# A change to a kernel

A Trainium2 kernel in raw Bass. Each change is traced through the code before it is run; then its result is given, and at the end why.

## The reference

~~~python
import jax, jax.numpy as jnp
from jax import lax
import numpy as np
D_MODEL = 2048
BATCH = 1
SEQ = 512
DEPTH = 1
CHUNK = 64
HEAD_DIM = 64
EPS = 1e-5
A_Q_HEADS = 16
A_KV_HEADS = 4
A_GROUP = A_Q_HEADS // A_KV_HEADS
A_WINDOW = 128
A_PREV_CHUNKS = A_WINDOW // CHUNK - 1
A_WIDTH = A_Q_HEADS * HEAD_DIM
A_KV_WIDTH = A_KV_HEADS * HEAD_DIM
B_HEADS = 16
B_PREV_CHUNKS = 8
B_REL_CLIP = 256
B_WIDTH = B_HEADS * HEAD_DIM
IN_WIDTH = A_WIDTH + 2 * A_KV_WIDTH + 3 * B_WIDTH
D_FF = 4 * D_MODEL
NEG_INF = -1e30
kernel_name = "gated_chunk_hybrid_swa_relbias_encoder"
def rms_norm(x, g):
    xf = x.astype(jnp.float32)
    y = xf * lax.rsqrt(jnp.mean(xf * xf, axis=-1, keepdims=True) + EPS)
    return (y * g.astype(jnp.float32)).astype(x.dtype)
def gather_band(k, n_prev):
    b, s, h, d = k.shape
    nc = s // CHUNK
    kc = k.reshape(b, nc, CHUNK, h, d)
    kp = jnp.pad(kc, ((0, 0), (n_prev, 0), (0, 0), (0, 0), (0, 0)))
    band = jnp.stack([kp[:, j:j + nc] for j in range(n_prev + 1)], axis=2)
    return band.reshape(b, nc, (n_prev + 1) * CHUNK, h, d)
def band_valid(nc, n_prev):
    c = np.arange(nc)[:, None]
    j = np.arange((n_prev + 1) * CHUNK)[None, :]
    return jnp.asarray(c - n_prev + j // CHUNK >= 0)
def band_rel(n_prev):
    i = np.arange(CHUNK)[:, None]
    j = np.arange((n_prev + 1) * CHUNK)[None, :]
    return n_prev * CHUNK + i - j
def chunk_band_attention(q, k, v, n_prev, bias, sinks):
    b, s, hk, g, dh = q.shape
    nc = s // CHUNK
    kw = (n_prev + 1) * CHUNK
    qc = q.reshape(b, nc, CHUNK, hk, g, dh)
    kb = gather_band(k, n_prev)
    vb = gather_band(v, n_prev)
    sc = jnp.einsum('bnqhgd,bnkhd->bnhgqk', qc, kb).astype(jnp.float32) * (dh ** -0.5) + bias
    valid = band_valid(nc, n_prev)[None, :, None, None, None, :]
    sc = jnp.where(valid, sc, NEG_INF)
    if sinks is not None:
        sink = jnp.broadcast_to(sinks.astype(jnp.float32)[None, None, :, :, None, None],
                                sc.shape[:-1] + (1,))
        p = jax.nn.softmax(jnp.concatenate([sc, sink], axis=-1), axis=-1)[..., :kw]
    else:
        p = jax.nn.softmax(sc, axis=-1)
    o = jnp.einsum('bnhgqk,bnkhd->bnqhgd', p.astype(v.dtype), vb)
    return o.reshape(b, s, hk * g * dh)
def alibi_bias():
    slopes = (2.0 ** (-8.0 * np.arange(1, A_Q_HEADS + 1) / A_Q_HEADS)).astype(np.float32)
    dist = np.abs(band_rel(A_PREV_CHUNKS)).astype(np.float32)
    bias = -slopes.reshape(A_KV_HEADS, A_GROUP)[:, :, None, None] * dist[None, None]
    return jnp.asarray(bias)
def rel_pos_bias(table):
    idx = np.clip(band_rel(B_PREV_CHUNKS), -B_REL_CLIP, B_REL_CLIP) + B_REL_CLIP
    return table.astype(jnp.float32)[:, idx][:, None]
def setup_inputs(seed: int = 0) -> dict:
    key = jax.random.key(seed)
    ks = jax.random.split(key, 16)
    f32 = jnp.float32
    def w(k, shape, fan_in):
        return jax.random.normal(k, shape, f32) * (fan_in ** -0.5)
    return {
        "x": jax.random.normal(ks[0], (BATCH, SEQ, D_MODEL), f32),
        "norm_mix_g": 1.0 + 0.05 * jax.random.normal(ks[1], (DEPTH, D_MODEL), f32),
        "w_in": w(ks[2], (DEPTH, D_MODEL, IN_WIDTH), D_MODEL),
        "a_sinks": 0.5 * jax.random.normal(ks[3], (DEPTH, A_KV_HEADS, A_GROUP), f32),
        "b_rel_bias": 0.1 * jax.random.normal(ks[4], (DEPTH, B_HEADS, 2 * B_REL_CLIP + 1), f32),
        "w_branch_a": w(ks[5], (DEPTH, A_WIDTH, D_MODEL), A_WIDTH),
        "w_branch_b": w(ks[6], (DEPTH, B_WIDTH, D_MODEL), B_WIDTH),
        "w_gate": w(ks[7], (DEPTH, D_MODEL, 2 * D_MODEL), D_MODEL),
        "w_out": w(ks[8], (DEPTH, D_MODEL, D_MODEL), D_MODEL),
        "norm_mlp_g": 1.0 + 0.05 * jax.random.normal(ks[9], (DEPTH, D_MODEL), f32),
        "w_mlp_in": w(ks[10], (DEPTH, D_MODEL, D_FF), D_MODEL),
        "w_mlp_out": w(ks[11], (DEPTH, D_FF, D_MODEL), D_FF),
        "norm_final_g": 1.0 + 0.05 * jax.random.normal(ks[12], (D_MODEL,), f32),
    }
def reference(x, norm_mix_g, w_in, a_sinks, b_rel_bias, w_branch_a, w_branch_b, w_gate,
              w_out, norm_mlp_g, w_mlp_in, w_mlp_out, norm_final_g):
    b, s, _ = x.shape
    bias_a = alibi_bias()
    h = x
    for l in range(DEPTH):
        xn = rms_norm(h, norm_mix_g[l])
        proj = xn @ w_in[l]
        o1 = A_WIDTH
        o2 = o1 + A_KV_WIDTH
        o3 = o2 + A_KV_WIDTH
        o4 = o3 + B_WIDTH
        o5 = o4 + B_WIDTH
        q_a = proj[..., :o1].reshape(b, s, A_KV_HEADS, A_GROUP, HEAD_DIM)
        k_a = proj[..., o1:o2].reshape(b, s, A_KV_HEADS, HEAD_DIM)
        v_a = proj[..., o2:o3].reshape(b, s, A_KV_HEADS, HEAD_DIM)
        q_b = proj[..., o3:o4].reshape(b, s, B_HEADS, 1, HEAD_DIM)
        k_b = proj[..., o4:o5].reshape(b, s, B_HEADS, HEAD_DIM)
        v_b = proj[..., o5:].reshape(b, s, B_HEADS, HEAD_DIM)
        att_a = chunk_band_attention(q_a, k_a, v_a, A_PREV_CHUNKS, bias_a, a_sinks[l])
        att_b = chunk_band_attention(q_b, k_b, v_b, B_PREV_CHUNKS,
                                     rel_pos_bias(b_rel_bias[l]), None)
        y_a = att_a @ w_branch_a[l]
        y_b = att_b @ w_branch_b[l]
        gates = jax.nn.sigmoid(xn @ w_gate[l])
        merged = gates[..., :D_MODEL] * y_a + gates[..., D_MODEL:] * y_b
        h = h + merged @ w_out[l]
        hn = rms_norm(h, norm_mlp_g[l])
        u = jnp.square(jax.nn.relu(hn @ w_mlp_in[l]))
        h = h + u @ w_mlp_out[l]
    return rms_norm(h, norm_final_g)
_drawn_inputs = setup_inputs
def setup_inputs(seed=0):
    import zlib
    import numpy as np
    out = dict(_drawn_inputs(seed))
    spreads = {}
    factors = {'norm_mix_g': 4.055, 'a_sinks': 52.776, 'b_rel_bias': 8.0, 'norm_mlp_g': 2.921}
    for name, (base, spread) in spreads.items():
        noise = np.random.default_rng([zlib.crc32(name.encode()), seed]).standard_normal(out[name].shape)
        drawn = base * np.exp(spread * noise) if base else spread * noise
        out[name] = __import__('jax').numpy.asarray(drawn.astype(out[name].dtype))
    for name, factor in factors.items():
        out[name] = (out[name] * factor).astype(out[name].dtype)
    return out
~~~

## The kernel

This version passes the check below. Parts that the changes do not touch are left out, as marked.

~~~python
from contextlib import ExitStack
import numpy as np
import concourse.bass as bass
from concourse import mybir
F32 = mybir.dt.float32
F32R = mybir.dt.float32r
ALU = mybir.AluOpType
ACT = mybir.ActivationFunctionType
AX = mybir.AxisListType
P = 128
D = 2048
SEQ = 512
CHUNK = 64
DH = 64
A_HEADS, A_KV, B_HEADS = 16, 4, 16
HEADS = A_HEADS + B_HEADS
A_WIDTH, A_KVW, B_WIDTH = A_HEADS * DH, A_KV * DH, B_HEADS * DH
REL = 256
D_FF = 4 * D
# ... lines 20 to 22 left out
KB = D // P
TT = SEQ // P
CB = 256
KU = 4
QC = 512
LAND, SPLIT = 4, 2
FC = D_FF // D
# ... lines 30 to 36 stand in the diff
COL0 = {("q", "a"): 0, ("k", "a"): A_WIDTH, ("v", "a"): A_WIDTH + A_KVW,
        ("q", "b"): A_WIDTH + 2 * A_KVW, ("k", "b"): A_WIDTH + 2 * A_KVW + B_WIDTH,
        ("v", "b"): A_WIDTH + 2 * A_KVW + 2 * B_WIDTH}
UNITS1 = KU * len(BLOCKS)
# ... lines 41 to 50 left out
def head_tiles(h):
    out, at = [], 0
    for t in range(TT):
        first = max(0, t - 1) if h < A_HEADS else 0
        n = (t - first + 1) * P
        if h < A_HEADS:
            bank, col = ((4, 0), (4, P), (5, 0), (5, 2 * P))[t]
        else:
            bank, col = ((4, 0), (4, P), (5, 0), (6, 0))[t]
# ... lines 60 to 63 left out
    tiles = head_tiles(h)
    return max(i for i in range(TT) if tiles[i][2] == tiles[t][2]) + 1
PV_BANK = 7
PROBS = sum(n for _, n, _, _, _ in head_tiles(HEADS - 1))
def build(nc, x, norm_mix_g, w_in, a_sinks, b_rel_bias, w_branch_a, w_branch_b, w_gate, w_out,
# ... lines 69 to 71 left out
    out_tiles = out[0].rearrange("(t p) d -> p t d", p=P)
# ... lines 73 to 75 left out
    wout, wup, wdown = rows(w_out), rows(w_mlp_in), rows(w_mlp_out)
    with ExitStack() as ctx:
        def sb(name, shape, dt=F32, into=ctx):
            return into.enter_context(nc.sbuf_tensor(name, shape, dt))
        def sem(name):
            return ctx.enter_context(nc.semaphore(name))
        bank = ctx.enter_context(nc.psum_tensor("bank", [P, 8, 512], F32))
# ... lines 83 to 86 left out
        xn_hi = sb("xn_hi", [P, KB, SEQ], F32R)
        xn_lo = sb("xn_lo", [P, KB, SEQ], F32R)
        side = sb("side", [P, 4096])
# ... lines 90 to 92 left out
        stat = sb("stat", [P, 6, TT])
# ... lines 94 to 110 left out
        at_hi = sb("at_hi", [P, KB, SEQ], F32R)
        at_lo = sb("at_lo", [P, KB, SEQ], F32R)
        gain_row = sb("gain_row", [P, D])
        x_tok = stream[:].rearrange("p (t d) -> p t d", t=TT)
# ... lines 115 to 117 left out
        h_norm = side[:].rearrange("p (s d) -> p s d", s=2)
        first_gain = side[:, 0:D]
# ... lines 120 to 134 left out
        var_ready = sem("var_ready")
        root_ready = sem("root_ready")
        rms_ready = sem("rms_ready")
        normed = sem("normed")
        turned = sem("turned")
        turned_hi = sem("turned_hi")
        turned_lo = sem("turned_lo")
# ... lines 142 to 144 left out
        unit_used = sem("unit_used")
# ... lines 146 to 170 left out
        gain2_landed = sem("gain2_landed")
        gain3_landed = sem("gain3_landed")
        tile_done = sem("tile_done")
        tile_added = sem("tile_added")
# ... lines 175 to 178 left out
        final_ready = sem("final_ready")
        stored = sem("stored")
        B2 = UNITS1 // 4
# ... lines 182 to 190 stand in the diff
        @block.sync
        def _(sp):
            def load(b, u, src, width):
                s = u % LAND
                if not (isinstance(b, int) and b == 0):
                    sp.wait_ge(unit_lo, 4 * b + (u - LAND + 1))
                dst = landing[:, s, :].rearrange("p (k n) -> p k n", n=width)
                sp.dma_start(dst, src).then_inc(unit_landed[s], 16)
# ... lines 199 to 201 left out
            def strip(h):
                if h >= 2:
                    sp.wait_ge(biased, TT * (h - 1))
                if h < A_HEADS:
                    sp.dma_start(strips[:, h % 2, 0:2 * P], alibi_in[h]).then_inc(strip_landed[h % 2], 16)
                else:
                    if h == A_HEADS:
                        sp.wait_ge(rel_stored, 16)
                    row = bass.AP(rel_rows.tensor, (h - A_HEADS) * REL_ROW, [[1, P], [1, STRIP]])
                    sp.dma_start(strips[:, h % 2, :], row).then_inc(strip_landed[h % 2], 16)
            for t in range(TT):
                sp.dma_start(x_tok[:, t, :], x_tiles[:, t, :]).then_inc(x_landed[t], 16)
                if t == 0:
                    sp.dma_start(first_gain, norm_mix_g[0:1, :].partition_broadcast(P)).then_inc(gain1_landed, 16)
            n = 0
            for c, (kind, mixer, i) in enumerate(BLOCKS):
# ... lines 218 to 221 left out
                for u in range(KU):
                    load(c, u, w[:, KU * u:KU * (u + 1), col:col + CB], CB)
                    if c == 0 and u == 0:
                        sp.wait_ge(rel_extended, 1)
                        sp.dma_start(rel_rows, rel_table).then_inc(rel_stored, 16)
# ... lines 227 to 236 left out
            with sp.Fori(0, LOOP2) as i:
                for j in range(2):
                    b = i * PER2 + (B2 + 3 * j)
                    load_branches(b, i * 2 + j)
                    load_block(b + 1, wga, i * (2 * CB) + (2 + j) * CB)
# ... lines 242 to 250 stand in the diff
                                sp.wait_ge(merged, NBR)
                            else:
                                sp.wait_ge(tile_added, TT * (r - 1))
                            sp.dma_start(x_again[:, r % 2], x_tiles[:, :, r * QC:(r + 1) * QC])\
                                .then_inc(x2_landed[r % 2], 16)
                    if q == 0 and u == 6:
                        sp.dma_start(gain_row[:], norm_mlp_g[0:1, :].partition_broadcast(P))\
                            .then_inc(gain2_landed, 16)
# ... lines 259 to 261 left out
            def load_down(b, k):
                for q in range(4):
                    for u in range(8):
# ... lines 265 to 281 stand in the diff
                s = u % SPLIT
                act.wait_ge(unit_landed[u % LAND], 16 * b + 16)
# ... lines 284 to 295 stand in the diff
                pair = bank[:, 2 * (c % 2):2 * (c % 2) + 2, :]
                if kind == "g":
# ... lines 298 to 302 left out
                if kind == "q":
# ... lines 304 to 306 left out
                    if mixer == "a":
                        r = (i % 2) * DH
                        for hh in range(4):
                            src = bank[(hh % 2) * DH:(hh % 2 + 1) * DH, 2 * (c % 2) + hh // 2, :]
                            ins = nc.scalar.activation(q_hi[r:r + DH, hh, :], src, ACT.Copy, scale=DH ** -0.5)
                    else:
                        ins = nc.scalar.activation(q_hi[:, 2 * (i % 2):2 * (i % 2) + 2, :], pair, ACT.Copy,
                                                   scale=DH ** -0.5)
                elif kind == "k":
                    if mixer == "b" and i:
                        act.wait_ge(scores_done, A_HEADS + 4 * (i - 1))
                    ins = nc.scalar.activation(k_hi[:, slot_of(mixer, i)], pair, ACT.Copy)
# ... lines 319 to 360 left out
            def root(t):
                act.wait_ge(var_ready, t + 1)
                nc.scalar.activation(stat[:, 2, t:t + 1], stat[:, 1, t:t + 1], ACT.Sqrt).then_inc(root_ready, 1)
# ... lines 364 to 374 stand in the diff
            split(B2, 0)
            stage(UNITS1 - 2)
# ... lines 377 to 388 left out
            def gates(b, u, s, m, nb):
                act.wait_ge(unit_used, 4 * b + (u + 1))
# ... lines 391 to 421 left out
            merged_part(2)
            for u in range(4):
                split(B2_END + 1, u)
                merged_part(3 + u)
            def sum_squares(q, t):
                nc.scalar.activation(at_hi[:, TT * q + t, :], x_tok[:, t, q * QC:(q + 1) * QC], ACT.Square,
                                     accum_out=squares[:, t, q:q + 1]).then_inc(squared, 1)
            def out_quarter(b, first_tile, prev, extra=None):
                for u in range(8):
                    split(b + u // 4, u % 4)
                    if u == 1 and extra is not None:
                        extra()
                    if u == 2 and prev is not None:
# ... lines 435 to 452 stand in the diff
                                     ACT.Relu).then_inc(relu_done, 1)
                act.wait_ge(sq_done, count + 1)
                nc.scalar.activation(xn_hi[:, 2 * j:2 * j + 2, :].rearrange("p b n -> p (b n)"), relu_sq, ACT.Copy)\
                    .then_inc(hidden_hi, 1)
            def up(b, count, started):
                for j in range(CB_CHUNK):
                    for u in range(4):
                        if j or u > 1 or not started:
                            split(b + j, u)
                        if u == 1 and j:
                            hidden(b + j - 1, j - 1, count + (j - 1))
            def down(b, count):
                for q in range(4):
                    for u in range(8):
                        split(b + 2 * q + u // 4, u % 4)
                        if q == 0 and u == 1:
                            hidden(b - 1, CB_CHUNK - 1, count + (CB_CHUNK - 1))
            up(B4, 0, True)
            with act.Fori(0, FC - 1) as f:
                down(f * 16 + (B4 + 8), f * CB_CHUNK)
# ... lines 473 to 492 stand in the diff
            def step(ins):
                steps[0] += 1
                ins.then_inc(stat_step, 1)
                dve.wait_ge(stat_step, steps[0])
            def split(b, u):
                s = u % SPLIT
                dve.wait_ge(unit_hi, 4 * b + (u + 1))
                nc.vector.tensor_tensor(w_lo[:, s, :], landing[:, u % LAND, :], w_hi[:, s, :].bitcast(F32),
                                        ALU.subtract).then_inc(unit_lo, 1)
            def inverse_rms(t0, t1, quarters, squares_count, roots_count):
                dve.wait_ge(squared, squares_count)
                if quarters > 1:
                    step(nc.vector.tensor_reduce(stat[:, 0, t0:t1], squares[:, t0:t1, 0:quarters], AX.X, ALU.add))
                    total = stat[:, 0, t0:t1]
                else:
                    total = squares[:, t0:t1, 0:1].rearrange("p t o -> p (t o)")
                v, root, r, a, c = (stat[:, k, t0:t1] for k in (1, 2, 3, 4, 5))
                nc.vector.tensor_scalar(v, total, 1.0 / D, EPS, ALU.mult, ALU.add).then_inc(var_ready, 1)
                dve.wait_ge(root_ready, roots_count)
                step(nc.vector.reciprocal(r, root))
                step(nc.vector.tensor_tensor(a, r, r, ALU.mult))
                step(nc.vector.tensor_tensor(c, a, v, ALU.mult))
# ... lines 515 to 527 stand in the diff
                    return
                dve.wait_ge(proj_hi, ready_count(c))
                pair = bank[:, 2 * (c % 2):2 * (c % 2) + 2, :]
                if kind == "q":
                    if mixer == "a":
                        r = (i % 2) * DH
                        for hh in range(4):
                            src = bank[(hh % 2) * DH:(hh % 2 + 1) * DH, 2 * (c % 2) + hh // 2, :]
                            ins = nc.vector.scalar_tensor_tensor(
                                out=q_lo[r:r + DH, hh, :], in0=src, scalar=DH ** -0.5,
                                in1=q_hi[r:r + DH, hh, :].bitcast(F32), op0=ALU.mult, op1=ALU.subtract)
                    else:
                        s = slice(2 * (i % 2), 2 * (i % 2) + 2)
                        ins = nc.vector.scalar_tensor_tensor(
# ... lines 542 to 551 left out
                ins.then_inc(proj_ready, 1)
            def biased_scores(h):
# ... lines 554 to 571 left out
                else:
                    nc.vector.tensor_scalar(neg_max[:], row_max[:], -1.0, None, ALU.mult).then_inc(max_ready, 1)
# ... lines 574 to 579 left out
            def normalise(h):
# ... lines 581 to 588 left out
                for t, (_, n, _, _, at) in enumerate(head_tiles(h)):
                    nc.vector.tensor_scalar(probs[:, at:at + n], probs[:, at:at + n], row_inv[:, t:t + 1], None,
                                            ALU.mult).then_inc(probs_ready, 1)
            def turned_probs(h):
                for t, (first, n, bk, col, _) in enumerate(head_tiles(h)):
                    dve.wait_ge(pt_hi_done, TT * h + bank_end(h, t))
                    nc.vector.tensor_tensor(pt_lo[:, t, first * P:first * P + n], bank[:, bk, col:col + n],
                                            pt_hi[:, t, first * P:first * P + n].bitcast(F32), ALU.subtract)\
                        .then_inc(pt_lo_done, 1)
            dve.wait_ge(rel_landed, 16)
            last = REL + P
# ... lines 600 to 618 stand in the diff
                if head is not None:
# ... lines 620 to 638 left out
            def scaled_a(b, s, nb):
                dve.wait_ge(unit_used, 4 * b + 2)
# ... lines 641 to 681 left out
            for u in range(4):
                split(B2_END + 1, u)
                if u == 1:
                    merge_b(B2_END, 0, NBR - 2)
# ... lines 686 to 705 stand in the diff
                for u in range(8):
                    split(B3 + 2 * q + u // 4, u % 4)
                    if q == 0 and u == 1:
                        merge_b(B2_END + 1, 1, NBR - 1)
# ... lines 710 to 728 stand in the diff
                    out=relu_sq, in0=bank[:, 2 * (j % 4):2 * (j % 4) + 2, :].rearrange("p b n -> p (b n)"),
                    scalar=0.0, in1=relu_z, op0=ALU.max, op1=ALU.mult).then_inc(sq_done, 1)
                dve.wait_ge(hidden_hi, count + 1)
# ... lines 732 to 748 stand in the diff
                        if q == 0 and u == 1:
# ... lines 750 to 784 stand in the diff
                pe.wait_ge(unit_lo, 4 * b + (u + 1))
# ... lines 786 to 788 left out
                for nb in range(2):
                    for k in range(KU):
                        cols = slice(nb * P, (nb + 1) * P)
                        ins = product(bank[:, pair + nb, :], wh[:, k, cols], wl[:, k, cols],
# ... lines 793 to 811 stand in the diff
                if h:
# ... lines 813 to 815 left out
                if mixer == "a":
                    r, qb, kb = (g % 2) * DH, hh, g // 2
                else:
                    r, qb, kb = (hh % 2) * DH, 2 * (g % 2) + hh // 2, hh // 2
                s = slot_of(mixer, g)
                for t, (first, n, bk, col, _) in enumerate(head_tiles(h)):
                    qs, ks = slice(t * P, (t + 1) * P), slice(first * P, first * P + n)
                    ins = product(bank[:, bk, col:col + n], q_hi[r:r + DH, qb, qs], q_lo[r:r + DH, qb, qs],
                                  k_hi[r:r + DH, s, kb, ks], k_lo[r:r + DH, s, kb, ks], True, True)
                ins.then_inc(scores_done, 1)
            def turn_probs(h):
                for t, (_, n, bk, col, at) in enumerate(head_tiles(h)):
                    pe.wait_ge(probs_ready, TT * h + t + 1)
                    for k in range(n // P):
                        ins = nc.tensor.transpose(bank[:, bk, col + k * P:col + (k + 1) * P],
                                                  probs[:, at + k * P:at + (k + 1) * P], identity[:])
                    ins.then_inc(pt_done, 1)
            def times_v(h):
# ... lines 834 to 840 left out
                for j in range(TT):
                    last = min(j + 2, TT) if h < A_HEADS else TT
                    dst = bank[:, PV_BANK, j * P:last * P].rearrange("p (t q) -> p t q", q=P)
                    for part in (pt_hi, pt_lo):
                        ins = nc.tensor.matmul(dst, v_parts[:, s, j, head, :],
                                               part[:, j:last, j * P:(j + 1) * P],
                                               start=j == 0 and part is pt_hi,
                                               stop=j == TT - 1 and part is pt_lo, skip_group_check=True)
# ... lines 849 to 855 stand in the diff
                kind, _, _ = BLOCKS[c]
                if u == 0 and c >= 2:
                    if BLOCKS[c - 2][0] == "g":
# ... lines 859 to 880 left out
            def gate_block(b, pair, left):
                pe.wait_ge(branch_b if pair else branch_a, left)
# ... lines 883 to 893 left out
            for u in range(2):
                features(B2_END + 1, u, 0, KU * u, u == 0, u == 1, at_hi, at_lo)
# ... lines 896 to 902 stand in the diff
                    wh = w_hi[:, s, :].rearrange("p (k n) -> p k n", n=QC)
                    wl = w_lo[:, s, :].rearrange("p (k n) -> p k n", n=QC)
                    if ready is not None:
# ... lines 906 to 920 stand in the diff
                        pe.wait_ge(att_ready, HEADS)
                    if q == 1 and t == 0:
                        pe.wait_ge(branch_b, NBR)
# ... lines 924 to 936 stand in the diff
                    if j >= 4:
                        pe.wait_ge(hidden_lo, count + (j - 3))
                    elif tiles is not None:
# ... lines 940 to 947 stand in the diff
                        if q >= 2:
                            pe.wait_ge(tile_added, tiles + (TT * (q - 2) + t + 1))
                    def ready(u):
                        pe.wait_ge(hidden_lo, count + (u + 1))
                    quarter(b + 2 * q, quad_of(False, q), before, xn_hi, xn_lo, ready if q == 0 else None)
            up(B4, 0, None)
            with pe.Fori(0, FC - 1) as f:
# ... lines 955 to 961 stand in the diff
    return A_HEADS if i == 0 else A_HEADS if i == 1 else A_HEADS + 4 * (i - 1)
# ... lines 963 to 987 left out
~~~

## The check

Each version is built for the chip and then run in the instruction-level simulator with its race detector on. The run must end, and the outputs must be finite and agree with the reference within bounds. A version can fail by a data race, a semaphore race, a deadlock, NaN or inf, wrong values, a read of memory that it has not written, or a refusal by the build. The simulator fills memory that was never written with NaN and refuses most reads of bytes that still belong to an earlier tile. The race detector takes semaphore waits and drains, with what follows from them, as order. Queue order serves between TensorE's matmuls and transposes, except in the row-tile case below; on another engine it does not order a compute instruction's write after an earlier compute instruction's read, whatever the distance. It also counts as data races, when nothing orders them, two engines on one PSUM bank and 32-partition quadrant, reads included; two matmuls from different row tiles of one tiling mode into one bank and quadrant; and two Pool instructions in which different Q7 cores both read or both write the same 16 partitions, the cores being counted from each operand's start partition. A wait on an engine's compute instruction covers its earlier compute instructions. Most reads of SBUF or PSUM bytes last written under another tensor's name are refused, padding included.

## Change 1, to the kernel above

~~~diff
--- before.py
+++ after.py
@@ -30,7 +30,7 @@
 CB_CHUNK = D // CB
 STRIP = 512
 REL_ROW = 640
-BLOCKS = ([("k", "a", 0), ("v", "a", 0), ("q", "a", 0), ("q", "a", 1), ("k", "b", 0), ("q", "a", 2),
+BLOCKS = ([("v", "a", 0), ("k", "a", 0), ("q", "a", 0), ("q", "a", 1), ("k", "b", 0), ("q", "a", 2),
            ("v", "b", 0), ("q", "a", 3), ("g", "a", 0), ("g", "b", 0), ("q", "b", 0)]
           + [(kind, "b", g) for g in (1, 2, 3) for kind in "qkv"]
           + [("g", "a", 1), ("g", "b", 1)])
@@ -182,9 +182,13 @@
         LOOP2, PER2 = 3, 6
         B2_END = B2 + LOOP2 * PER2
         B3 = B2_END + 2
-        B4 = B3 + 8
+        B4 = B3 + 10
         N_BLOCKS1 = len(BLOCKS)
         NBR = D // CB
+        ROUND3 = 3 * (TT - 1) + 2
+        ROUND = 4 * (TT - 1)
+        def turn_bank(second, t, g):
+            return g + (4 * (t % 2) if not second else (4, 4, 0, 4)[t])
         def quad_of(phase3, q):
             return 4 * ((q + 1) % 2) if phase3 else 4 * (q % 2)
         block = ctx.enter_context(nc.Block())
@@ -242,9 +246,10 @@
                     load_block(b + 2, wga, i * (2 * CB) + (D + (2 + j) * CB))
             for j in range(2):
                 load_branches(B2_END + j, NBR - 2 + j)
-            for q in range(4):
+            for q in range(5):
                 for u in range(8):
-                    load(B3 + 2 * q + u // 4, u % 4, wout[:, 2 * u:2 * u + 2, q * QC:(q + 1) * QC], QC)
+                    cols = slice(min(q, 3) * QC, (min(q, 3) + 1) * QC)
+                    load(B3 + 2 * q + u // 4, u % 4, wout[:, 2 * u:2 * u + 2, cols], QC)
                     if u == 5:
                         for r in ((0, 1) if q == 0 else (q + 1,) if q < 3 else ()):
                             if r < 2:
@@ -265,17 +270,22 @@
                         load(b + 2 * q + u // 4, u % 4,
                              wdown[:, bass.ds(k + 2 * u, 2), q * QC:(q + 1) * QC], QC)
             load_up(B4, 0)
-            sp.wait_ge(normed, 2 * TT)
+            sp.wait_ge(normed, 8 * TT)
             sp.dma_start(gain_row[:], norm_final_g.rearrange("(o d) -> o d", o=1).partition_broadcast(P))\
                 .then_inc(gain3_landed, 16)
             with sp.Fori(0, FC - 1) as f:
                 load_down(f * 16 + (B4 + 8), f * KB)
                 load_up(f * 16 + (B4 + 16), f * D + D)
-            load_down(B4 + 16 * (FC - 1) + 8, KB * (FC - 1))
+            last = B4 + 16 * (FC - 1) + 8
+            load_down(last, KB * (FC - 1))
+            for u in range(8):
+                load(last + 8 + u // 4, u % 4, wdown[:, KB * (FC - 1) + 2 * u:KB * (FC - 1) + 2 * u + 2, 3 * QC:], QC)
             for t in range(TT):
-                sp.wait_ge(final_ready, t + 1)
-                sp.dma_start(out_tiles[:, t, :], x_tok[:, t, :]).then_inc(stored, 16)
-            sp.wait_ge(stored, 16 * TT)
+                for half in range(2):
+                    sp.wait_ge(final_ready, 4 * t + 2 * half + 2)
+                    cols = slice(half * D // 2, (half + 1) * D // 2)
+                    sp.dma_start(out_tiles[:, t, cols], x_tok[:, t, cols]).then_inc(stored, 16)
+            sp.wait_ge(stored, 16 * 2 * TT)
         @block.scalar
         def _(act):
             def split(b, u):
@@ -284,12 +294,11 @@
                 if not (isinstance(b, int) and 4 * b + u < SPLIT):
                     act.wait_ge(unit_used, 4 * b + (u - SPLIT + 1))
                 nc.scalar.activation(w_hi[:, s, :], landing[:, u % LAND, :], ACT.Copy).then_inc(unit_hi, 1)
-            def turn_hi(t, first, x_hi, x_lo):
-                for g in range(4):
-                    act.wait_ge(turned, first + 4 * t + g + 1)
-                    src = bank[:, 4 * (t % 2) + g, :].rearrange("p (k s) -> p k s", k=4)
-                    nc.scalar.activation(x_hi[:, 4 * g:4 * g + 4, t * P:(t + 1) * P], src, ACT.Copy)\
-                        .then_inc(turned_hi, 1)
+            def turn_hi(t, g, second, x_hi):
+                act.wait_ge(turned, 16 * second + 4 * t + g + 1)
+                src = bank[:, turn_bank(second, t, g), :].rearrange("p (k s) -> p k s", k=4)
+                nc.scalar.activation(x_hi[:, 4 * g:4 * g + 4, t * P:(t + 1) * P], src, ACT.Copy)\
+                    .then_inc(turned_hi, 1)
             def evacuate(c):
                 kind, mixer, i = BLOCKS[c]
                 act.wait_ge(unit_used, KU * (c + 1))
@@ -364,11 +373,13 @@
             for t in range(TT):
                 mean_square(t)
                 root(t)
-                if t == TT - 1:
+                if t == 2:
                     split(0, 0)
                 if t >= 1:
-                    turn_hi(t - 1, 0, xn_hi, xn_lo)
-            turn_hi(TT - 1, 0, xn_hi, xn_lo)
+                    for g in range(4):
+                        turn_hi(t - 1, g, 0, xn_hi)
+            for g in range(4):
+                turn_hi(TT - 1, g, 0, xn_hi)
             for n in range(1, UNITS1):
                 split(n // 4, n % 4)
                 stage(n - 2)
@@ -435,18 +446,35 @@
                         for t in range(TT):
                             act.wait_ge(tile_added, first_tile + t + 1)
                             sum_squares(prev, t)
+            def last_tiles(first_tile, t0, roots):
+                for t in (t0, t0 + 1):
+                    act.wait_ge(tile_added, first_tile + 3 * TT + t + 1)
+                    sum_squares(3, t)
+                act.wait_ge(var_ready, roots)
+                nc.scalar.activation(stat[:, 2, t0:t0 + 2], stat[:, 1, t0:t0 + 2], ACT.Sqrt).then_inc(root_ready, 1)
             out_quarter(B3, 0, None, lambda: merged_part(NBR - 1))
             for q in range(1, 4):
                 out_quarter(B3 + 2 * q, TT * (q - 1), q - 1)
+            for u in range(8):
+                split(B3 + 8 + u // 4, u % 4)
+                if u == 2:
+                    last_tiles(0, 0, TT + 1)
+                if u == 5:
+                    turn_hi(0, 0, 1, at_hi)
+                    turn_hi(0, 1, 1, at_hi)
+                if u == 6:
+                    turn_hi(0, 2, 1, at_hi)
+                    turn_hi(0, 3, 1, at_hi)
             split(B4, 0)
+            turn_hi(1, 0, 1, at_hi)
+            turn_hi(1, 1, 1, at_hi)
             split(B4, 1)
-            for t in range(TT):
-                act.wait_ge(tile_added, 3 * TT + t + 1)
-                sum_squares(3, t)
-            act.wait_ge(var_ready, TT + 1)
-            nc.scalar.activation(stat[:, 2, :], stat[:, 1, :], ACT.Sqrt).then_inc(root_ready, 1)
-            for t in range(TT):
-                turn_hi(t, 4 * TT, at_hi, at_lo)
+            last_tiles(0, 2, TT + 2)
+            turn_hi(1, 2, 1, at_hi)
+            turn_hi(1, 3, 1, at_hi)
+            for t in (2, 3):
+                for g in range(4):
+                    turn_hi(t, g, 1, at_hi)
             def hidden(b, j, count):
                 act.wait_ge(unit_used, 4 * b + 4)
                 nc.scalar.activation(relu_z, bank[:, 2 * (j % 4):2 * (j % 4) + 2, :].rearrange("p b n -> p (b n)"),
@@ -473,20 +501,18 @@
                 up(f * 16 + (B4 + 16), f * CB_CHUNK + CB_CHUNK, False)
             last = B4 + 16 * (FC - 1) + 8
             tiles_before = 4 * TT + 4 * TT * (FC - 1)
-            for q in range(4):
+            for q in range(5):
                 for u in range(8):
                     split(last + 2 * q + u // 4, u % 4)
                     if q == 0 and u == 1:
                         hidden(last - 1, CB_CHUNK - 1, CB_CHUNK * FC - 1)
-                    if q > 0 and u == 2:
+                    if 0 < q < 4 and u == 2:
                         for t in range(TT):
                             act.wait_ge(tile_added, tiles_before + TT * (q - 1) + t + 1)
                             sum_squares(q - 1, t)
-            for t in range(TT):
-                act.wait_ge(tile_added, tiles_before + 3 * TT + t + 1)
-                sum_squares(3, t)
-            act.wait_ge(var_ready, TT + 2)
-            nc.scalar.activation(stat[:, 2, :], stat[:, 1, :], ACT.Sqrt).then_inc(root_ready, 1)
+                    if q == 4 and u == 2:
+                        last_tiles(tiles_before, 0, TT + 3)
+            last_tiles(tiles_before, 2, TT + 4)
         @block.vector
         def _(dve):
             steps = [0]
@@ -515,13 +541,16 @@
                 step(nc.vector.tensor_scalar(a, c, -0.5, 1.5, ALU.mult, ALU.add))
                 step(nc.vector.tensor_tensor(c, r, a, ALU.mult))
                 return c
-            def turn_lo(t, first, x_hi, x_lo):
-                for g in range(4):
-                    dve.wait_ge(turned_hi, first + 4 * t + g + 1)
-                    src = bank[:, 4 * (t % 2) + g, :].rearrange("p (k s) -> p k s", k=4)
-                    nc.vector.tensor_tensor(x_lo[:, 4 * g:4 * g + 4, t * P:(t + 1) * P], src,
-                                            x_hi[:, 4 * g:4 * g + 4, t * P:(t + 1) * P].bitcast(F32),
-                                            ALU.subtract).then_inc(turned_lo, 1)
+            def turn_lo(t, g, second, x_hi, x_lo):
+                dve.wait_ge(turned_hi, 16 * second + 4 * t + g + 1)
+                src = bank[:, turn_bank(second, t, g), :].rearrange("p (k s) -> p k s", k=4)
+                nc.vector.tensor_tensor(x_lo[:, 4 * g:4 * g + 4, t * P:(t + 1) * P], src,
+                                        x_hi[:, 4 * g:4 * g + 4, t * P:(t + 1) * P].bitcast(F32),
+                                        ALU.subtract).then_inc(turned_lo, 1)
+            def scale(dst, t, g, inverse, gain, done):
+                cols = slice(g * QC, (g + 1) * QC)
+                nc.vector.scalar_tensor_tensor(out=dst[:, cols], in0=x_tok[:, t, cols], scalar=inverse,
+                                               in1=gain[:, cols], op0=ALU.mult, op1=ALU.mult).then_inc(done, 1)
             def evacuate(c):
                 kind, mixer, i = BLOCKS[c]
                 if kind == "g":
@@ -600,19 +629,18 @@
             nc.vector.tensor_copy(rel_table[:, last:REL_ROW],
                                   rel_table[:, last - 1:last].broadcast_to([B_HEADS, REL_ROW - last]))\
                 .then_inc(rel_extended, 1)
-            def normalise_first(t):
+            for t in range(TT):
                 c = inverse_rms(t, t + 1, 1, t + 1, t + 1)
                 if t == 0:
                     dve.wait_ge(gain1_landed, 16)
-                nc.vector.scalar_tensor_tensor(out=x_tok[:, t, :], in0=x_tok[:, t, :], scalar=c, in1=first_gain,
-                                               op0=ALU.mult, op1=ALU.mult).then_inc(normed, 1)
-            for t in range(TT):
-                normalise_first(t)
-                if t == TT - 1:
+                if t == 2:
                     split(0, 0)
-                if t >= 1:
-                    turn_lo(t - 1, 0, xn_hi, xn_lo)
-            turn_lo(TT - 1, 0, xn_hi, xn_lo)
+                for g in range(4):
+                    scale(x_tok[:, t, :], t, g, c, first_gain, normed)
+                    if t >= 1:
+                        turn_lo(t - 1, g, 0, xn_hi, xn_lo)
+            for g in range(4):
+                turn_lo(TT - 1, g, 0, xn_hi, xn_lo)
             for n in range(1, UNITS1 + 1):
                 m = n - 2
                 head = SCORES_AT.index(m) if m in SCORES_AT else None
@@ -686,20 +714,25 @@
                 if u == 3:
                     scaled_a(B2_END + 1, 1, NBR - 1)
                 merged_part(3 + u)
-            def tile_complete(t, quarter, b):
-                if t < TT - 1:
-                    dve.wait_ge(tile_done, (TT - 1) * quarter + (t + 1))
+            def tile_complete(k, tiles, before, b):
+                if k < tiles - 1:
+                    dve.wait_ge(tile_done, before + (k + 1))
                 else:
                     dve.wait_ge(unit_used, 4 * b + 8)
-            def residual(q, t, quarter, b):
-                tile_complete(t, quarter, b)
+            def residual(q, t, before, b):
+                tile_complete(t, TT, before, b)
+                add_tile(q, t)
+            def add_tile(q, t):
                 dst = x_tok[:, t, q * QC:(q + 1) * QC]
                 nc.vector.tensor_tensor(dst, dst, bank[:, quad_of(False, q) + t, :], ALU.add)\
                     .then_inc(tile_added, 1)
-            def residual3(q):
+            def residual3(q, tiles=range(TT)):
                 dve.wait_ge(x2_landed[q % 2], 16 * (q // 2 + 1))
-                for t in range(TT):
-                    tile_complete(t, q, B3 + 2 * q)
+                for t in tiles:
+                    if q < 3:
+                        tile_complete(t, TT, (TT - 1) * q, B3 + 2 * q)
+                    else:
+                        tile_complete(t % 2, 2, (TT - 1) * q + t // 2, B3 + 2 * q + t // 2 * 2)
                     nc.vector.tensor_tensor(x_tok[:, t, q * QC:(q + 1) * QC], x_again[:, q % 2, t, :],
                                             bank[:, quad_of(True, q) + t, :], ALU.add).then_inc(tile_added, 1)
             for q in range(4):
@@ -710,19 +743,47 @@
                         merged_part(NBR - 1)
                     if q > 0 and u == 1:
                         residual3(q - 1)
+            def pieces(t, gs, c):
+                for g in gs:
+                    if 1 <= t <= 2:
+                        dve.wait_ge(turned, 16 + 4 * (t - 1) + g + 1)
+                    scale(h_norm[:, t // 3, :], t, g, c, gain_row, normed)
+            for u in range(8):
+                split(B3 + 8 + u // 4, u % 4)
+                if u == 1:
+                    residual3(3, (0, 1))
+                if u == 2:
+                    c = inverse_rms(0, 2, 4, TT + 14, TT + 1)
+                    dve.wait_ge(gain2_landed, 16)
+                    pieces(0, (0, 1), c[:, 0:1])
+                if u == 3:
+                    pieces(0, (2, 3), c[:, 0:1])
+                if u == 5:
+                    turn_lo(0, 0, 1, at_hi, at_lo)
+                    pieces(1, (0,), c[:, 1:2])
+                    turn_lo(0, 1, 1, at_hi, at_lo)
+                if u == 6:
+                    pieces(1, (1,), c[:, 1:2])
+                    turn_lo(0, 2, 1, at_hi, at_lo)
+                    turn_lo(0, 3, 1, at_hi, at_lo)
+                if u == 7:
+                    pieces(1, (2, 3), c[:, 1:2])
             split(B4, 0)
+            turn_lo(1, 0, 1, at_hi, at_lo)
+            turn_lo(1, 1, 1, at_hi, at_lo)
             split(B4, 1)
-            residual3(3)
-            c = inverse_rms(0, TT, 4, TT + 4 * TT, TT + 1)
-            dve.wait_ge(gain2_landed, 16)
-            for t in range(TT):
-                if t >= 2:
-                    dve.wait_ge(turned, 4 * TT + 4 * (t - 1))
-                nc.vector.scalar_tensor_tensor(out=h_norm[:, t % 2, :], in0=x_tok[:, t, :], scalar=c[:, t:t + 1],
-                                               in1=gain_row[:], op0=ALU.mult, op1=ALU.mult).then_inc(normed, 1)
-                if t >= 1:
-                    turn_lo(t - 1, 4 * TT, at_hi, at_lo)
-            turn_lo(TT - 1, 4 * TT, at_hi, at_lo)
+            residual3(3, (2, 3))
+            c = inverse_rms(2, 4, 4, TT + 16, TT + 2)
+            pieces(2, (0, 1), c[:, 0:1])
+            turn_lo(1, 2, 1, at_hi, at_lo)
+            pieces(2, (2,), c[:, 0:1])
+            turn_lo(1, 3, 1, at_hi, at_lo)
+            pieces(2, (3,), c[:, 0:1])
+            for g in range(4):
+                pieces(3, (g,), c[:, 1:2])
+                turn_lo(2, g, 1, at_hi, at_lo)
+            for g in range(4):
+                turn_lo(3, g, 1, at_hi, at_lo)
             def hidden(j, count):
                 dve.wait_ge(relu_done, count + 1)
                 nc.vector.scalar_tensor_tensor(
@@ -732,17 +793,17 @@
                 nc.vector.tensor_tensor(xn_lo[:, 2 * j:2 * j + 2, :].rearrange("p b n -> p (b n)"), relu_sq,
                                         xn_hi[:, 2 * j:2 * j + 2, :].rearrange("p b n -> p (b n)").bitcast(F32),
                                         ALU.subtract).then_inc(hidden_lo, 1)
-            def up(b, count, started, quarter):
+            def up(b, count, started, before):
                 for j in range(CB_CHUNK):
                     for u in range(4):
                         if j or u > 1 or not started:
                             split(b + j, u)
                         if u == 1 and j:
                             hidden(j - 1, count + (j - 1))
-                        if u == 1 and not j and quarter is not None:
+                        if u == 1 and not j and before is not None:
                             for t in range(TT):
-                                residual(3, t, quarter + 3, b - 2)
-            def down(b, count, quarter):
+                                residual(3, t, before + 3 * (TT - 1), b - 2)
+            def down(b, count, before):
                 for q in range(4):
                     for u in range(8):
                         split(b + 2 * q + u // 4, u % 4)
@@ -750,35 +811,54 @@
                             hidden(CB_CHUNK - 1, count + (CB_CHUNK - 1))
                         if q > 0 and u == 1:
                             for t in range(TT):
-                                residual(q - 1, t, quarter + (q - 1), b + 2 * (q - 1))
+                                residual(q - 1, t, before + (TT - 1) * (q - 1), b + 2 * (q - 1))
             up(B4, 0, True, None)
             with dve.Fori(0, FC - 1) as f:
-                down(f * 16 + (B4 + 8), f * CB_CHUNK, f * 4 + 4)
-                up(f * 16 + (B4 + 16), f * CB_CHUNK + CB_CHUNK, False, f * 4 + 4)
+                down(f * 16 + (B4 + 8), f * CB_CHUNK, f * ROUND + ROUND3)
+                up(f * 16 + (B4 + 16), f * CB_CHUNK + CB_CHUNK, False, f * ROUND + ROUND3)
             last = B4 + 16 * (FC - 1) + 8
-            down(last, CB_CHUNK * (FC - 1), 4 * FC)
-            for t in range(TT):
-                residual(3, t, 4 * FC + 3, last + 6)
-            c = inverse_rms(0, TT, 4, TT + 8 * TT, TT + 2)
-            dve.wait_ge(gain3_landed, 16)
-            for t in range(TT):
-                nc.vector.scalar_tensor_tensor(out=x_tok[:, t, :], in0=x_tok[:, t, :], scalar=c[:, t:t + 1],
-                                               in1=gain_row[:], op0=ALU.mult, op1=ALU.mult)\
-                    .then_inc(final_ready, 1)
+            before = ROUND3 + ROUND * (FC - 1)
+            down(last, CB_CHUNK * (FC - 1), before)
+            def finish(t, gs, c):
+                for g in gs:
+                    scale(x_tok[:, t, :], t, g, c, gain_row, final_ready)
+            for u in range(8):
+                split(last + 8 + u // 4, u % 4)
+                if u == 1:
+                    for t in (0, 1):
+                        tile_complete(t, 2, before + 3 * (TT - 1), last + 6)
+                        add_tile(3, t)
+                if u == 2:
+                    c = inverse_rms(0, 2, 4, TT + 16 + 14, TT + 3)
+                    dve.wait_ge(gain3_landed, 16)
+                if u in (3, 4, 5, 6):
+                    finish((u - 3) // 2, (0, 1) if u % 2 else (2, 3), c[:, (u - 3) // 2:(u - 3) // 2 + 1])
+            for t in (2, 3):
+                tile_complete(t - 2, 2, before + 3 * (TT - 1) + 1, last + 8)
+                add_tile(3, t)
+            c = inverse_rms(2, 4, 4, TT + 16 + 16, TT + 4)
+            for t in (2, 3):
+                finish(t, range(4), c[:, t - 2:t - 1])
         @block.tensor
         def _(pe):
             def product(dst, a_hi, a_lo, b_hi, b_lo, start, stop, **kw):
                 nc.tensor.matmul(dst, a_hi, b_hi, start=start, stop=False, **kw)
                 nc.tensor.matmul(dst, a_hi, b_lo, start=False, stop=False, **kw)
                 return nc.tensor.matmul(dst, a_lo, b_hi, start=False, stop=stop, **kw)
-            def turn(t, first, src):
-                pe.wait_ge(normed, first // 4 + t + 1)
-                for g in range(4):
-                    if t >= 2 or first:
-                        if t >= 2:
-                            pe.wait_ge(turned_lo, first + 4 * (t - 2) + g + 1)
+            def turn(t, gs, second, src):
+                for g in gs:
+                    pe.wait_ge(normed, 16 * second + 4 * t + g + 1)
+                    if second:
+                        if t in (1, 3):
+                            pe.wait_ge(turned_lo, 16 + 4 * (1 if t == 3 else 0) + g + 1)
+                        if t == 2:
+                            pe.wait_ge(tile_added, 4 * TT)
+                        if t == 0:
+                            pe.wait_ge(tile_added, 3 * TT)
+                    elif t >= 2:
+                        pe.wait_ge(turned_lo, 4 * (t - 2) + g + 1)
                     for k in range(4):
-                        ins = nc.tensor.transpose(bank[:, 4 * (t % 2) + g, k * P:(k + 1) * P],
+                        ins = nc.tensor.transpose(bank[:, turn_bank(second, t, g), k * P:(k + 1) * P],
                                                   src[:, (4 * g + k) * P:(4 * g + k + 1) * P], identity[:])
                     ins.then_inc(turned, 1)
             def features(b, u, pair, k0, first, last, x_hi, x_lo):
@@ -793,19 +873,20 @@
                                       x_hi[:, k0 + k, :], x_lo[:, k0 + k, :],
                                       first and k == 0, last and k == KU - 1)
                 ins.then_inc(unit_used, 1)
-            def values(b, u, pair):
+            def values(b, u, pair, tiles=range(TT)):
                 pe.wait_ge(unit_lo, 4 * b + (u + 1))
                 s = u % SPLIT
                 wh = w_hi[:, s, :].rearrange("p (k n) -> p k n", n=CB)
                 wl = w_lo[:, s, :].rearrange("p (k n) -> p k n", n=CB)
-                for k in range(KU):
-                    for t in range(TT):
+                for t in tiles:
+                    for k in range(KU):
                         cols = slice(t * P, (t + 1) * P)
                         kb = KU * u + k
                         dst = bank[:, pair + t // 2, (t % 2) * CB:(t % 2 + 1) * CB]
                         ins = product(dst, xn_hi[:, kb, cols], xn_lo[:, kb, cols], wh[:, k, :], wl[:, k, :],
                                       kb == 0 and t % 2 == 0, kb == KB - 1, skip_group_check=True)
-                ins.then_inc(unit_used, 1)
+                if t == TT - 1:
+                    ins.then_inc(unit_used, 1)
             def scores(h):
                 mixer, g = ("a", h // 4) if h < A_HEADS else ("b", (h - A_HEADS) // 4)
                 hh = h % 4
@@ -849,7 +930,7 @@
                 ins.then_inc(pv_done, 1)
             pe.wait_ge(const_landed, 32)
             for t in range(TT):
-                turn(t, 0, x_tok[:, t, :])
+                turn(t, range(4), 0, x_tok[:, t, :])
             pe.wait_ge(turned_lo, 4 * TT)
             for n in range(UNITS1):
                 c, u = n // KU, n % KU
@@ -896,7 +977,7 @@
             pe.wait_ge(branch_b, NBR - 1)
             for u in range(2):
                 features(B2_END + 1, 2 + u, 2, KB // 2 + KU * u, u == 0, u == 1, at_hi, at_lo)
-            def quarter(b, first_bank, before, x_hi, x_lo, ready=None):
+            def quarter(b, first_bank, before, x_hi, x_lo, ready=None, tiles=range(TT), after=None):
                 for u in range(8):
                     pe.wait_ge(unit_lo, 4 * b + (u + 1))
                     s = u % SPLIT
@@ -906,15 +987,17 @@
                         ready(u)
                     for k in range(2):
                         kb = 2 * u + k
-                        for t in range(TT):
+                        for t in tiles:
                             if kb == 0:
                                 before(t)
                             cols = slice(t * P, (t + 1) * P)
                             ins = product(bank[:, first_bank + t, :], x_hi[:, kb, cols], x_lo[:, kb, cols],
                                           wh[:, k, :], wl[:, k, :], kb == 0, kb == KB - 1)
-                            if kb == KB - 1 and t < TT - 1:
+                            if kb == KB - 1 and t != tiles[-1]:
                                 ins.then_inc(tile_done, 1)
                     ins.then_inc(unit_used, 1)
+                    if after is not None:
+                        after(u)
             def before3(q):
                 def wait(t):
                     if q == 0 and t == 0:
@@ -924,13 +1007,17 @@
                     if q >= 2:
                         pe.wait_ge(tile_added, TT * (q - 2) + t + 1)
                 return wait
-            for q in range(4):
+            for q in range(3):
                 quarter(B3 + 2 * q, quad_of(True, q), before3(q), xn_hi, xn_lo,
                         (lambda u: pe.wait_ge(merged_lo, u + 1)) if q == 0 else None)
-            for t in range(TT):
-                if t < 2:
-                    pe.wait_ge(tile_added, 4 * TT)
-                turn(t, 4 * TT, h_norm[:, t % 2, :])
+            quarter(B3 + 6, quad_of(True, 3), before3(3), xn_hi, xn_lo, None, (0, 1))
+            def turn_first_tiles(u):
+                for at, t, gs in ((3, 0, (0, 1)), (4, 0, (2, 3)), (6, 1, (0, 1)), (7, 1, (2, 3))):
+                    if u == at:
+                        turn(t, gs, 1, h_norm[:, 0, :])
+            quarter(B3 + 8, quad_of(True, 3), before3(3), xn_hi, xn_lo, None, (2, 3), turn_first_tiles)
+            turn(2, range(4), 1, h_norm[:, 0, :])
+            turn(3, range(4), 1, h_norm[:, 1, :])
             pe.wait_ge(turned_lo, 8 * TT)
             def up(b, count, tiles):
                 for j in range(CB_CHUNK):
@@ -940,8 +1027,8 @@
                         pe.wait_ge(tile_added, tiles + 2 * TT + 2 * j + 2)
                     for u in range(4):
                         features(b + j, u, 2 * (j % 4), KU * u, u == 0, u == 3, at_hi, at_lo)
-            def down(b, count, tiles):
-                for q in range(4):
+            def down(b, count, tiles, quarters=range(4)):
+                for q in quarters:
                     def before(t, q=q):
                         if q < 2 and t % 2 == 0:
                             pe.wait_ge(hidden_lo, count + (5 + 2 * q + t // 2))
@@ -955,7 +1042,12 @@
                 tiles = f * (4 * TT) + 4 * TT
                 down(f * 16 + (B4 + 8), f * CB_CHUNK, tiles)
                 up(f * 16 + (B4 + 16), f * CB_CHUNK + CB_CHUNK, tiles)
-            down(B4 + 16 * (FC - 1) + 8, CB_CHUNK * (FC - 1), 4 * TT * FC)
+            last = B4 + 16 * (FC - 1) + 8
+            down(last, CB_CHUNK * (FC - 1), 4 * TT * FC, range(3))
+            def before_last(t):
+                pe.wait_ge(tile_added, 4 * TT * FC + TT + t + 1)
+            quarter(last + 6, quad_of(False, 3), before_last, xn_hi, xn_lo, None, (0, 1))
+            quarter(last + 8, quad_of(False, 3), before_last, xn_hi, xn_lo, None, (2, 3))
 def last_scores_before_q(mixer, i):
     if mixer == "a":
         return 4 * (i - 1) if i >= 2 else 0
~~~

### Trace

1. The hunks in order.
- BLOCKS: `v,a,0` now precedes `k,a,0`.
- Constants: B4 becomes B3 + 10; `ROUND3` = 11, `ROUND` = 12; `turn_bank` maps the second norm's tiles 0, 1, 2, 3 to banks 4+g, 4+g, g, 4+g.
- sync: a fifth pass of `wout`, a repeat of quarter 3; gain3 waits `normed` 32; an extra `wdown` pass; half-tile stores on `final_ready`.
- scalar: `turn_hi` per group g; split(0,0) at t == 2; `last_tiles` squares two tiles at a time and takes their root; second-norm `turn_hi` calls begin in the extra pass.
- vector: `turn_lo` per group, `scale` per 512 columns, `tile_complete`/`residual3` over tile subsets, `pieces` into `h_norm[:, t // 3, :]`, `finish`.
- tensor: `turn` per group; `values` loops tiles outermost; `quarter` takes `tiles` and `after`; the last quarters are split into tiles (0,1) and (2,3).

2. `values` order. Do accumulation bits survive t outside k? At u = 0, t = 0, k = 0 starts its bank; t = 1 shares the bank in the other 256 columns and has no start. Its bits are clear after t = 0's start, so its first write overwrites, as the Trainium skill's PSUM page describes. At t = 2 the other bank starts afresh. The readiness counts for the swapped blocks lie partly in left-out lines, which settle nothing here.

3. First norm, counts. `normed` rises 4 per tile; `turn` waits 4t+g+1. At t = 0, g = 0 it waits 1; at t = 3, g = 3 it waits 16. From t = 2, `turned_lo` 4(t−2)+g+1 frees bank 4(t%2)+g. Can split(0,0) at t == 2 block? ACT issues root(2), then the split; DVE takes var, root, then waits `unit_hi` 1. ACT needs only a landed DMA, so nothing cycles. The destination of `mean_square` is left out.

4. Phase 3 `tile_done`. Quarters 0 to 2 add 3 each, giving 9. Quarter B3+6 with tiles (0,1) adds 1, giving 10; quarter B3+8 adds 1, giving 11 = ROUND3. `residual3(3, (0, 1))` calls `tile_complete(0, 2, 9, B3+6)` and waits 10, then for t = 1 `unit_used` 4(B3+6)+8. For t = 2 the wait is 11, for t = 3 it is 4(B3+8)+8. These agree.

5. Extra pass, possible cycles. DVE at u = 1 adds tiles 0 and 1 (`tile_added` 14). ACT at u = 2 waits 13 and 14, squares, and `squared` reaches TT+14, which DVE awaits after its own split of u = 2. `var_ready` TT+1 and `root_ready` TT+1 follow. `pieces(0, (0,1))` brings `normed` to 18; PE after u = 3 transposes groups 0 and 1 of tile 0. At u = 5 ACT waits `turned` 17 and 18, already due. DVE's `pieces(1, (0,))` waits 17. PE after u = 6 waits `normed` 21 and 22, given at u = 5 and u = 6. After u = 7 it needs 23 and 24, given by DVE at u = 7. PE's `unit_used` increments precede each `after`, so ACT's splits do not wait on the turns. No cycle forms.

6. Banks in that pass. `quad_of(True, 3)` is 0, so tiles accumulate in banks 0 to 3. Tiles 0 and 1 are transposed into banks 4 to 7: tile 0 waits `tile_added` 12, which is quarter 2 evacuated; tile 1 waits `turned_lo` 17+g. Tile 2 uses banks 0 to 3 after `tile_added` 16. Tile 3 waits `turned_lo` 21+g. DVE reads banks 0 and 1 while PE writes 2 and 3. For each turned group, DVE's `turn_lo` reads the bank after ACT's `turn_hi` through `turned_hi`. No collision appears.

7. `h_norm` slot reuse. Tiles 0, 1, 2 share slot 0. `pieces(1)` waits `turned` 16+g+1 and `pieces(2)` waits 20+g+1, both transposes of the same 512 columns. Tile 3 has slot 1. Whether `x_again` shares `side` is in left-out lines; its slot 0 is last read by residual3(2), which `squared` TT+14 covers, and slot 1 by residual3(3), which TT+16 covers.

8. Scratch of the squares against the turned tiles. The unchanged line is `nc.scalar.activation(at_hi[:, TT * q + t, :], x_tok[...], ACT.Square, accum_out=...)`. It writes all 512 columns of one `at_hi` block: q = 3 gives blocks 12, 13, 14, 15 for t = 0 to 3. `turn_hi(t, g, 1, at_hi)` writes `x_hi[:, 4*g:4*g+4, t*P:(t+1)*P]`, so g = 3 fills blocks 12 to 15. Do any of these now come before a square?
- u = 2: `last_tiles(0, 0, TT+1)` writes blocks 12 and 13. This precedes every turn, so it is harmless.
- u = 6: `turn_hi(0, 3, 1, at_hi)` fills blocks 12 to 15, columns 0 to 127.
- After split(B4, 1): `last_tiles(0, 2, TT + 2)` runs `sum_squares(3, 2)` over `at_hi[:, 14, :]` and `sum_squares(3, 3)` over `at_hi[:, 15, :]`, columns 0 to 511.

So tile 0's turned values in blocks 14 and 15 are replaced by squares of the residual stream. Tile 1's groups 0 and 1 occupy blocks 0 to 7 and survive; its groups 2 and 3 are turned after the squares, as are tiles 2 and 3.

9. Is anything rewriting those bytes before use? The remaining writes are `turn_hi(1, 2..3)`, `turn_hi(2, ..)` and `turn_hi(3, ..)`, covering columns 128 to 511 only. Nothing restores columns 0 to 127 of blocks 14 and 15. PE then runs `up` with `features(b + j, u, ..., at_hi, at_lo)`; u = 3 contracts blocks 12 to 15. `at_lo` there still holds the right small remainder, so hi + lo is wrong for 256 of 2048 features of the first 128 tokens. All four rounds of `up` read them.

10. Would it show as a race instead? `sum_squares(3, 2)` waits `tile_added` 15, which DVE raises after `turn_lo(0, 3)`, itself after `turned_hi`; so the overwrite is ordered behind both the write and the read. `turn_hi(1, 3)` follows `var_ready` TT+2, which follows `squared` TT+16. PE's reads follow `turned_lo` 32, which follows the later turns. Every access is ordered, and the bytes are finite.

11. Tail. The last round's `before` = 11 + 36 = 47; quarters 0 to 2 add 9; tiles (0,1) wait 57 and tiles (2,3) wait 58, matching one increment each. `squared` TT+30 and TT+32 match 12+2 and 2 more. `final_ready` 4t+2·half+2 matches four scales per tile. `before_last` waits quarter 1's adds in the same banks 4 to 7. The tail's squares land in `at_hi` after the last `up`.

12. Weighing. The printed semaphores close without a cycle or unordered access. The overwrite of `at_hi` blocks 14 and 15 by the late squares happens on every schedule. A square of h stands in place of a normalised value of h, through a ReLU-squared MLP, so the first 128 output rows should be finite and far from the reference. The forecast is wrong values.

Verdict before the run: it gives wrong values (chance of passing: 3 in 100).

### Result

The version gave wrong values.

~~~text
output 0 (1, 512, 2048): relative error 5.699e-01 (under 2e-2 is asked for); farthest at (0, 67, 1696): 2.5748188495635986 for -2.969743013381958
~~~

## Trying a fix

Step 8 found it: `sum_squares(3, 2)` and `sum_squares(3, 3)` replace columns 0 to 127 of `at_hi` blocks 14 and 15 after `turn_hi(0, 3, 1, at_hi)`. The farthest element, (0, 67, 1696), lies in token tile 0, and 5.699e-01 against 2e-2 fits the corruption of 256 features.

~~~diff
--- before.py
+++ after.py
@@ -435,6 +435,8 @@
                 split(B2_END + 1, u)
                 merged_part(3 + u)
-            def sum_squares(q, t):
-                nc.scalar.activation(at_hi[:, TT * q + t, :], x_tok[:, t, q * QC:(q + 1) * QC], ACT.Square,
+            def sum_squares(q, t, scratch=None):
+                if scratch is None:
+                    scratch = at_hi[:, TT * q + t, :]
+                nc.scalar.activation(scratch, x_tok[:, t, q * QC:(q + 1) * QC], ACT.Square,
                                      accum_out=squares[:, t, q:q + 1]).then_inc(squared, 1)
             def out_quarter(b, first_tile, prev, extra=None):
@@ -450,5 +452,5 @@
                 for t in (t0, t0 + 1):
                     act.wait_ge(tile_added, first_tile + 3 * TT + t + 1)
-                    sum_squares(3, t)
+                    sum_squares(3, t, x_again[:, 1, t, :] if first_tile == 0 else None)
                 act.wait_ge(var_ready, roots)
                 nc.scalar.activation(stat[:, 2, t0:t0 + 2], stat[:, 1, t0:t0 + 2], ACT.Sqrt).then_inc(root_ready, 1)
~~~

Quarter 3's squares now land in `x_again[:, 1, t, :]`, whose last reader is the addition that raises the awaited `tile_added`. If that storage aliases `h_norm` slot 1, `pieces(3, ...)` writes it only after `squared` TT+16. The tail keeps `at_hi`, idle there. No count or allocation changes. The remaining risk is an alias in a left-out line or a second numerical fault hidden by the first; both look small. Chance of passing: 90 in 100.

The patched version passed the check.

The pass confirms that moving the output of `sum_squares(3, t)` off `at_hi` cures the fault; the patched version was not run on a chip. It keeps the whole change and adds no wait. The try left open how `x_again` is stored, which rests on left-out lines. By the printed waits `bank[:, t, :]` would also do there, though this was not run: its sums are added by `tile_added`, and `turn(2, ...)` rewrites it only after these squares.

## Why change 1 failed

The deciding rule comes from the code: an `activation` run for its `accum_out` still writes its main output, so those bytes must be dead from that moment. In the earlier kernel all four `sum_squares(3, t)` ran before any second-norm `turn_hi`, which then overwrote the squares. A chip would likely give the same wrong numbers, since the printed waits fix the order (not run).

The trace in hindsight. Step 8 decided it, and steps 9 and 10 correctly carried it through. One clause is too broad: step 5 says that ACT's splits do not wait on the turns. `split` waits `unit_used` of the unit two earlier, and PE raises that only after the turns that followed still earlier units, so ACT's split at u == 6 comes behind the turn after u == 3. That turn needs only what DVE gives at u == 2, and each later turn that holds back a split likewise needs only what comes before that split, so the conclusion of no cycle stands.

Recounted and agreeing: `tile_done` 9, 10, 11, then 47, 56, 57, 58; `squared` TT+14, TT+16, TT+30, TT+32; `tile_added` 15 before `sum_squares(3, 2)`; `turned_lo` 17+g and 21+g.

Left-out lines limit step 2 (counts for the swapped blocks), step 3 (destination of `mean_square`) and step 7 (whether `x_again` shares `side`). The patched version keeps those parts and passes, so in the simulator none of them breaks the check; the pass does not tell how `x_again` is stored. The run showed no second fault.

To carry over. When an instruction run for its `accum_out` changes its place, or another write to the bytes of its main output does, check that discarded output: compare the blocks and columns it writes with what has since been stored there, because full ordering hides the overwrite from a race detector.
